# A change to a kernel

A Trainium2 kernel in raw Bass. Each change is traced through the code before it is run; then its result is given, and at the end why.

## The inputs

From the reference program:

~~~python
D_MODEL = 1024
BATCH = 1
SEQ = 256
DEPTH = 2
GRID_W = 64
HEAD_DIM = 64
Q_BLOCK = 128
NORM_EPS = 1e-6
NEG_INF = -1e30
ROPE_THETA = 500000.0
PARTIAL_ROPE_DIM = HEAD_DIM // 4
GQA_Q_HEADS = 8
GQA_KV_HEADS = 2
GQA_GROUP = GQA_Q_HEADS // GQA_KV_HEADS
AXIAL_THETA = 10000.0
MLA_HEADS = 8
MLA_Q_RANK = 256
MLA_KV_RANK = 128
MLA_NOPE_DIM = 64
MLA_ROPE_DIM = 32
MLA_V_DIM = 64
MLA_ROPE_THETA = 10000.0
AB_SPLITS = (GQA_Q_HEADS * HEAD_DIM,
             GQA_Q_HEADS * HEAD_DIM + GQA_KV_HEADS * HEAD_DIM,
             GQA_Q_HEADS * HEAD_DIM + 2 * GQA_KV_HEADS * HEAD_DIM,
             GQA_Q_HEADS * HEAD_DIM + 2 * GQA_KV_HEADS * HEAD_DIM + MLA_Q_RANK,
             GQA_Q_HEADS * HEAD_DIM + 2 * GQA_KV_HEADS * HEAD_DIM + MLA_Q_RANK + MLA_KV_RANK)
AB_IN_WIDTH = AB_SPLITS[-1] + MLA_ROPE_DIM
AB_OUT_WIDTH = GQA_Q_HEADS * HEAD_DIM + MLA_HEADS * MLA_V_DIM
DIL_CONFIGS = ((128, 1), (512, 4), (2048, 16))
DIL_GROUPS = len(DIL_CONFIGS)
D_FF = 3584
def setup_inputs(seed: int = 0) -> dict:
    key = jax.random.key(seed)
    ks = list(jax.random.split(key, 32))
    counter = [0]
    def nk():
        counter[0] += 1
        return ks[counter[0] - 1]
    def w(shape, fan_in):
        return jax.random.normal(nk(), shape, jnp.float32) * (fan_in ** -0.5)
    def g(shape):
        return 1.0 + 0.05 * jax.random.normal(nk(), shape, jnp.float32)
    D = D_MODEL
    return {
        'x': jax.random.normal(nk(), (BATCH, SEQ, D), jnp.float32),
        'p': jax.random.normal(nk(), (DEPTH, BATCH, SEQ, PLE_DIM), jnp.float32),
        'mix_pre_g': g((DEPTH, D)),
        'mix_post_g': g((DEPTH, D)),
        'ffn_pre_g': g((DEPTH, D)),
        'ffn_post_g': g((DEPTH, D)),
        'ple_w_proj': w((DEPTH, PLE_DIM, D), PLE_DIM),
        'ple_gate_norm_g': g((DEPTH, D)),
        'ple_w_gate': w((DEPTH, D, D), D),
        'ple_post_g': g((DEPTH, D)),
        'ab_w_in': w((N_EVEN, D, AB_IN_WIDTH), D),
        'gqa_q_norm_g': g((N_EVEN, HEAD_DIM)),
        'gqa_k_norm_g': g((N_EVEN, HEAD_DIM)),
        'mla_q_norm_g': g((N_EVEN, MLA_Q_RANK)),
        'mla_w_uq': w((N_EVEN, MLA_Q_RANK, MLA_HEADS * (MLA_NOPE_DIM + MLA_ROPE_DIM)), MLA_Q_RANK),
        'mla_kv_norm_g': g((N_EVEN, MLA_KV_RANK)),
        'mla_w_ukv': w((N_EVEN, MLA_KV_RANK, MLA_HEADS * (MLA_NOPE_DIM + MLA_V_DIM)), MLA_KV_RANK),
        'ab_w_out': w((N_EVEN, AB_OUT_WIDTH, D), AB_OUT_WIDTH),
        'ffn_w_gate': w((N_EVEN, D, D_FF), D),
        'ffn_w_up': w((N_EVEN, D, D_FF), D),
        'ffn_w_down': w((N_EVEN, D_FF, D), D_FF),
        'dil_w_qkv': w((N_ODD, D, DIL_IN_WIDTH), D),
        'dil_w_out': w((N_ODD, DIL_OUT_WIDTH, D), DIL_OUT_WIDTH),
        'moe_w_router': w((N_ODD, D, N_EXPERTS), D),
        'moe_w_gate': w((N_ODD, N_EXPERTS, D, D_FF_EXPERT), D),
        'moe_w_up': w((N_ODD, N_EXPERTS, D, D_FF_EXPERT), D),
        'moe_w_down': w((N_ODD, N_EXPERTS, D_FF_EXPERT, D), D_FF_EXPERT),
    }
def setup_inputs(seed=0):
    import zlib
    import numpy as np
    out = dict(_drawn_inputs(seed))
    spreads = {}
    factors = {}
    for name, (base, spread) in spreads.items():
        noise = np.random.default_rng([zlib.crc32(name.encode()), seed]).standard_normal(out[name].shape)
        drawn = base * np.exp(spread * noise) if base else spread * noise
        out[name] = __import__('jax').numpy.asarray(drawn.astype(out[name].dtype))
    for name, factor in factors.items():
        out[name] = (out[name] * factor).astype(out[name].dtype)
    return out
~~~

## The kernel

This version passes the check below. Parts that the changes do not touch are left out, as marked.

~~~python
from contextlib import ExitStack
import numpy as np
import concourse.bass as bass
from concourse import mybir
P = 128
F32 = mybir.dt.float32
F32R = mybir.dt.float32r
I32 = mybir.dt.int32
ACT = mybir.ActivationFunctionType
ALU = mybir.AluOpType
AX_X = mybir.AxisListType.X
SEQ, D = 256, 1024
T = SEQ // P
KD = D // P
# ... lines 15 to 18 left out
ZQ, ZK, ZV, ZCQ, ZCKV, ZKR, ZW = 0, 512, 640, 768, 1024, 1152, 1184
# ... lines 20 to 32 left out
C_IN, N_IN = 0, KD
C_UQ = C_IN + N_IN
# ... lines 35 to 42 left out
Z_BANKS = ((0, 384), (384, 768), (768, ZW))
# ... lines 44 to 58 left out
TAB_RES = _w
# ... lines 60 to 62 left out
def hybrid_encoder(nc, x, p, mix_pre_g, mix_post_g, ffn_pre_g, ffn_post_g, ple_w_proj, ple_gate_norm_g,
                   ple_w_gate, ple_post_g, ab_w_in, gqa_q_norm_g, gqa_k_norm_g, mla_q_norm_g, mla_w_uq,
                   mla_kv_norm_g, mla_w_ukv, ab_w_out, ffn_w_gate, ffn_w_up, ffn_w_down, dil_w_qkv,
                   dil_w_out, moe_w_router, moe_w_gate, moe_w_up, moe_w_down, tables, out):
    ctx = ExitStack()
    with ctx:
        def sb(name, shape, dt=F32):
            return ctx.enter_context(nc.sbuf_tensor(name, shape, dt))
        def sem(name):
            return ctx.enter_context(nc.semaphore(name))
        ps = ctx.enter_context(nc.psum_tensor("ps", [P, 8, BANK], F32))
# ... lines 74 to 81 left out
        tab = sb("tab", [P, TAB_RES])
# ... lines 83 to 112 left out
        def table(name, *dims):
            a, n = TAB[name]
            return tab[:, a:a + n]
# ... lines 116 to 118 left out
        small = arena[0:51, 4096:4096 + P]
        zqk = carve(T * ZV, 0).rearrange("p (t n) -> p t n", t=T)
        zl = carve(T * (ZW - ZCQ)).rearrange("p (t n) -> p t n", t=T)
# ... lines 122 to 134 left out
        assert MH * SEQ <= T * (ZV + ZW - ZCQ)
# ... lines 136 to 156 left out
        sel = carve(T * P).rearrange("p (t n) -> p t n", t=T)
        selg = carve(T * P).rearrange("p (t n) -> p t n", t=T)
        selT = carve(T * P).rearrange("p (t n) -> p t n", t=T)
        moetab = carve(3 * P)
        tri, ones, iota = (moetab[:, i * P:(i + 1) * P] for i in range(3))
        xr = carve(KD * SEQ).rearrange("p (k n) -> p k n", k=KD)
        xgh = carve(KD * P, 0, 1).rearrange("p (k n) -> p k n", k=KD)
        xgl = carve(KD * P, None, 1).rearrange("p (k n) -> p k n", k=KD)
        mhTh = carve(2 * BANK, None, 1).rearrange("p (b n) -> p b n", b=2)
        mhTl = carve(2 * BANK, None, 1).rearrange("p (b n) -> p b n", b=2)
        pe_rows = carve(T * PD, ARENA - T * PD).rearrange("p (t n) -> p t n", t=T)
        pTh = carve(PK * SEQ, FT * SEQ, 1).rearrange("p (k n) -> p k n", k=PK)
        pTl = carve(PK * SEQ, None, 1).rearrange("p (k n) -> p k n", k=PK)
        tab_in = sem("tab_in")
# ... lines 171 to 177 stand in the diff
        p_in = sem("p_in")
        slot_in = [sem(f"slot_in{i}") for i in range(RAW)]
        whi_ok = sem("whi_ok")
        split_ok = sem("split_ok")
        chunk_used = sem("chunk_used")
        acc_zero = sem("acc_zero")
        mqT_ok = sem("mqT_ok")
        mkT_ok = sem("mkT_ok")
        out_done = sem("out_done")
        dve_step = sem("dve_step")
        act_step = sem("act_step")
        eps_ok = sem("eps_ok")
        gt_tr = sem("gt_tr")
        gt_ok = sem("gt_ok")
        rstd_ok = sem("rstd_ok")
        xn_ok = sem("xn_ok")
        xn_tr = sem("xn_tr")
        xp_ok = sem("xp_ok")
        xh_ok = sem("xh_ok")
        xT_ok = sem("xT_ok")
# ... lines 198 to 210 left out
        z_mm = sem("z_mm")
# ... lines 212 to 268 left out
        for a in range(N_IN):
            chunks.append((kt_rows(ab_w_in[0])[:, a:a + 1, :], 1, ZW))
# ... lines 271 to 280 left out
        for kind, c, half in FFN:
# ... lines 282 to 335 left out
                used(eng, n, rounds)
            else:
                eng.wait_ge(s, count)
        def gates_ready(eng, l, t):
            if l == 0 and t:
                used(eng, C_QKV - 1)
            else:
                eng.wait_ge(pl_mm, 2 * l - (1 if l else 0) + t + 1)
        def hidden_used(eng, r, c):
            used(eng, C_MOE - 1 if c < 2 else C_MOE + FFN_AT["d", c - 2, 1], r)
        def of(x, n):
            return x.unsqueeze(2).to_broadcast([P, x.shape[1], n])
        def bank(b, n=BANK):
            return ps[:, b, 0:n]
# ... lines 350 to 356 stand in the diff
        def probs(u):
            return (probs0 if u < N_U0 else probs1)[:, u % 3, :]
        def oT_before(u):
            return u // 2 if u < N_U0 else N_U0 // 2 + (u - N_U0) // 4
        def o_bank(u):
            return 4 + oT_before(u) % 2
# ... lines 363 to 369 stand in the diff
            def expert_loads(e, r):
                for j, (kind, c, half) in enumerate(FFN):
                    source = ffn_source(kind, c, half, *[w[e] for w in experts_w])
                    load(sp, C_MOE + j, *source, r)
            with sp.Fori(0, NE) as e:
                expert_loads(e, e)
            for i, source in enumerate(ple_source(1)):
                load(sp, C_MOE + i, *source, NE)
            for t in range(T):
                sp.wait_ge(h_ok, 2 * 5 + t + 1)
                sp.dma_start(out.rearrange("b (p t) d -> p t (b d)", t=T)[:, t, :], h[:, t, :]).then_inc(out_done, 16)
            sp.wait_ge(out_done, 16 * T)
        @block.gpsimd
# ... lines 383 to 393 stand in the diff
                pool.dma_start(gb[:, n, :], rows_of(g[0:1, :], D)).then_inc(gb_in[n], 16)
            pool.dma_start(wr[:, :, :], kt_rows(moe_w_router[0])).then_inc(wr_in, 16)
            pool.wait_ge(oT_ok, N_U0 // 2)
            pool.dma_start(pe_rows, p[0, 0].rearrange("(p t) n -> p t n", t=T)).then_inc(p_in, 16)
            pool.wait_ge(h_ok, 2 * 3)
            for n, g in enumerate((mix_post_g, ffn_post_g, ple_post_g)):
                pool.dma_start(gb[:, n, :], rows_of(g[1:2, :], D)).then_inc(gb_in[n], 16)
            pool.wait_ge(d_tr, 10)
            pool.dma_start(mask, tables[:, TAB_MASK:TAB_ALL].rearrange("p (t n) -> p t n", t=T)).then_inc(mask_in, 16)
            pool.wait_ge(oT_ok, N_U0 // 2 + DH // 2)
            pool.dma_start(moetab, tables[:, TAB_MOE:TAB_MASK]).then_inc(moetab_in, 16)
            pool.dma_start(pe_rows, p[1, 0].rearrange("(p t) n -> p t n", t=T)).then_inc(p_in, 16)
            pool.memset(acc, 0.0).then_inc(acc_zero, 1)
        @block.scalar
        def _(act):
            def copy(out, in_, scale=1.0):
                return act.activation(out, in_, ACT.Copy, scale=scale)
            steps = [0]
            def link(ins):
                steps[0] += 1
                ins.then_inc(act_step, 1)
                act.wait_ge(act_step, steps[0])
            def mean_square(scratch, rows, mean):
                return act.activation(scratch, rows, ACT.Square, scale=rows.shape[-1] ** -0.5, accum_out=mean)
            def inverse_root(out, mean, ok):
                link(act.activation(out, mean, ACT.Ln, bias=eps[:, 0:1]))
                act.activation(out, out, ACT.Exp, scale=-0.5).then_inc(ok, 1)
# ... lines 421 to 434 stand in the diff
                    at = (slice(None), slice(4 * half, 4 * half + 4), slice(t * P, (t + 1) * P))
                    upper(xTh[at], product(i, q), xh_ok)
            def post(j, y):
                for t in range(T):
                    output_ready(act, j, t)
                    mean_square(arena[:, t * D:(t + 1) * D], y(t), pss[:, t:t + 1]).then_inc(ysq_ok, 1)
                    act.wait_ge(ysq_ok, 2 * j + t + 1)
                    inverse_root(prstd[:, t:t + 1], pss[:, t:t + 1], prstd_ok)
            def exps(u):
                act.wait_ge(sc_max, u + 1)
                if u < N_U0:
                    if u >= 3:
                        act.wait_ge(pr_tr, u - 2)
                    s = GQA_SCALE if u < N_GQA else MLA_SCALE
                    for t in range(T):
                        last = act.activation(probs(u)[:, t * SEQ:(t + 1) * SEQ],
                                              ps[:, S_BANK[u % 3], t * SEQ:(t + 1) * SEQ], ACT.Exp,
                                              bias=snm[:, u % 3, t:t + 1], scale=s, accum_out=ssum[:, u % 3, t:t + 1])
                else:
                    last = act.activation(probs(u), probs(u), ACT.Exp, bias=snm[:, u % 3, 0:1],
                                          accum_out=ssum[:, u % 3, 0:1])
                last.then_inc(sc_exp, 1)
            def prT(u):
                act.wait_ge(pr_tr, u + 1)
# ... lines 459 to 471 stand in the diff
                act.preload_act_table_set("sigmoid_and_others")
                for t in range(T):
                    gates_ready(act, l, t)
                    act.activation(xn[:, t, :], pair(4 + 2 * t), ACT.Sigmoid).then_inc(pl_gate, 1)
                act.preload_act_table_set("natural_log_exp_and_others")
            def embedding_hi(l):
                act.wait_ge(p_tr, l + 1)
                upper(pTh.rearrange("p k n -> p (k n)"), bank(0), ph_ok)
            def ffn_step(n0, s, kind, c, half, r, f0):
                if kind == "g" and half:
                    for b in range(2):
                        first_or_used(act, f_g, f0 * NFC + c + 1, n0 + s, b, r)
                        if c:
                            act.wait_ge(fp_ok, f0 * 2 * NFC + 2 * c - 1 + b)
                        act.activation(sg[:, 2 * b:2 * b + 2, :].rearrange("p f n -> p (f n)"), bank(b),
                                       ACT.Silu).then_inc(f_silu, 1)
                if kind == "u" and half:
                    if c >= 2:
                        used(act, n0 + FFN_AT["d", c - 2, 1], r)
# ... lines 491 to 501 stand in the diff
                zb = ps[:, 3 * t:3 * t + 3, :]
                copy(zqk[:, t, 0:384], zb[:, 0, 0:384])
                copy(zqk[:, t, 384:ZV], zb[:, 1, 0:ZV - 384])
                copy(zv[:, t, :], zb[:, 1, ZV - 384:384])
                copy(zl[:, t, :], zb[:, 2, 0:ZW - ZCQ]).then_inc(z_ok, 1)
            act.wait_ge(z_ok, T)
            for t in range(T):
                mean_square(xf[:, 1280:1536], zl[:, t, 0:256], hss[:, t, 10:11])
                link(mean_square(xf[:, 1536:1664], zl[:, t, 256:384], hss[:, t, 11:12]))
            for t in range(T):
                act.wait_ge(lp_ok, t + 1)
                upper(latTh[:, :, t * P:(t + 1) * P], lat[:, :, t * P:(t + 1) * P], lh_ok)
            act.wait_ge(hss_ok, 1)
            inverse_root(hrs[:, :, :], hss[:, :, :], hrs_ok)
            act.wait_ge(hrs_ok, 1)
            ahead(C_UQ + 2)
            for t in range(T):
                first_or_used(act, up_mm, 1, C_UQ, t)
                copy(qm[:, t, :, :].rearrange("p h n -> p (h n)").rearrange("p (b n) -> p b n", b=2),
                     ps[:, 2 * t:2 * t + 2, 0:384], hrs[:, t, 10:11]).then_inc(up_ok, 1)
            ahead(C_UKV + 2)
            act.wait_ge(qk_tr, 3)
            for t in range(T):
                first_or_used(act, up_mm, 2, C_UKV, t)
                kv = pair(4 + 2 * t).rearrange("p (h n) -> p h n", h=MH)
                copy(km[:, t, :, 0:MN], kv[:, :, 0:MN], hrs[:, t, 11:12])
                copy(vm[:, t, :, :], kv[:, :, MN:], hrs[:, t, 11:12]).then_inc(up_ok, 1)
            ahead(C_UKV + 3)
            for b in range(4):
                act.wait_ge(m_tr, b + 1)
                copy(qmT[0:MQ, 2 * b:2 * b + 2, :].rearrange("p h n -> p (h n)"), ps[0:MQ, b, :]).then_inc(mqT_ok, 1)
            attention(0, N_U0, 2)
# ... lines 534 to 539 stand in the diff
                if step == ("d", NFC - 1, 0):
                    embedding_hi(0)
                    act.preload_act_table_set("natural_log_exp_and_others")
            post(1, lambda t: pair(4 + 2 * t))
            pre(2)
            ahead(C_QKV + 1)
            ple(0)
            post(2, lambda t: xn[:, t, :])
            pre(3)
            for c in range(9):
                g, kind = divmod(c, 3)
                n = C_QKV + 2 * c + 1
                ahead(n + 2)
                for t in range(T):
                    first_or_used(act, dz_mm, c + 1, n, t)
# ... lines 555 to 564 left out
            ahead(C_MOE + 1)
            pre(4)
# ... lines 567 to 576 left out
            def expert(r):
                for j, (kind, c, half) in enumerate(FFN):
                    chunk_hi(act, C_MOE + j + 2, r)
                    if (kind, half) == ("g", 1):
                        used(act, C_MOE + j, r)
                        act.wait_ge(m_h, r * NFC + c + 1)
                        act.activation(msg, bank(0), ACT.Silu).then_inc(m_silu, 1)
# ... lines 584 to 586 left out
                        hidden_hi(r, NFC - 1)
                for half in range(2):
                    if half:
                        used(act, C_MOE + N_FFN - 1, r)
                    else:
                        act.wait_ge(m_y, r + 2)
                    act.wait_ge(m_sc, r * 4 + 1)
                    copy(ysb[:, half * BANK:(half + 1) * BANK], bank(4 + half)).then_inc(m_ysb, 1)
                for s in (f_silu, fh_ok):
                    act.sem_inc(s, 2 * NFC)
            def full_expert(r):
                act.wait_ge(m_xg, r * 2 + 3)
                for s, step in enumerate(FFN):
                    chunk_hi(act, C_MOE + s + 2, r)
                    ffn_step(C_MOE, s, *step, r, r + 1)
# ... lines 602 to 607 stand in the diff
                many = act.value_load(fulli[0:1, bass.ds(e, 1)], min_val=0, max_val=1)
                with act.If(many > 0):
                    full_expert(e)
                with act.If(many < 1):
                    expert(e)
                gathered_hi(e + 1)
            act.wait_ge(m_xg, 2 * NE + 3)
            embedding_hi(1)
            act.preload_act_table_set("natural_log_exp_and_others")
            post(4, lambda t: acc[:, t, :])
            pre(5)
            for i in range(2, N_PLE):
                chunk_hi(act, C_MOE + i, NE)
            ple(1)
            post(5, lambda t: xn[:, t, :])
        @block.vector
        def _(dve):
            steps = [0]
            def link(ins):
                steps[0] += 1
                ins.then_inc(dve_step, 1)
                dve.wait_ge(dve_step, steps[0])
# ... lines 630 to 640 stand in the diff
                    at = (slice(None), slice(4 * half, 4 * half + 4), slice(t * P, (t + 1) * P))
                    lower(xTl[at], product(i, q), xTh[at], xT_ok)
                for q in range(4):
                    t, half = divmod(q, 2)
                    dve.wait_ge(xn_tr, 4 * i + q + 1)
                    a = GAIN[kind] + KD * l + 4 * half
                    dve.tensor_tensor(product(i, q), bank(PRE_BANK[i] + q).rearrange("p (k n) -> p k n", k=4),
                                      of(gT[:, a:a + 4], P), ALU.mult).then_inc(xp_ok, 1)
                    if q and i != 4:
                        rest(q - 1)
                if i == 4:
                    return rest
                rest(3)
            def post(j, y):
                g, l = j % 3, j // 3
# ... lines 656 to 662 left out
            def rotate(out, rows_, cos, sin, half, a, b):
                dve.tensor_tensor(a, rows_, cos, ALU.mult)
                lo, hi = slice(0, half), slice(half, 2 * half)
# ... lines 666 to 676 left out
                    if u >= N_U0 + 3:
                        dve.wait_ge(pr_tr, u - 2)
                    link(dve.tensor_tensor_reduce(out=probs(u), in0=bank(S_BANK[b]), in1=mask[:, u % T, :],
                                                  scale=HD ** -0.5, scalar=-3e38, op0=ALU.add, op1=ALU.max,
                                                  accum_out=smax[:, b, 0:1]))
                    dve.tensor_scalar(snm[:, b, 0:1], smax[:, b, 0:1], -1.0, None, ALU.mult).then_inc(sc_max, 1)
            def normalise(u):
                b = u % 3
                dve.wait_ge(sc_exp, u + 1)
                n = T if u < N_U0 else 1
                link(dve.reciprocal(srec[:, b, 0:n], ssum[:, b, 0:n]))
                w = BANK // n
                for t in range(n):
                    q = dve.tensor_scalar(probs(u)[:, t * w:(t + 1) * w], probs(u)[:, t * w:(t + 1) * w],
# ... lines 691 to 703 stand in the diff
            def embedding_lo(l):
                dve.wait_ge(ph_ok, l + 1)
                lower(pTl.rearrange("p k n -> p (k n)"), bank(0), pTh.rearrange("p k n -> p (k n)"), pT_ok)
            def ple(l):
                if l == 0:
                    ahead(C_QKV + 1)
                else:
                    for i in range(2, N_PLE):
                        chunk_lo(dve, C_MOE + i, NE)
                for t in range(T):
                    dve.wait_ge(pl_gate, 2 * l + t + 1)
                    dve.tensor_tensor(xn[:, t, :], pair(2 * t), xn[:, t, :], ALU.mult).then_inc(y_ok, 1)
            def ffn_step(n0, s, kind, c, half, r, f0):
                if kind == "u" and half:
                    for b in range(2):
                        dve.wait_ge(f_silu, f0 * 2 * NFC + 2 * c + b + 1)
                        first_or_used(dve, f_u, f0 * NFC + c + 1, n0 + s, b, r)
                        if c:
                            dve.wait_ge(f_h, f0 * 2 * NFC + 2 * c)
                        dve.tensor_tensor(hp[:, 2 * b:2 * b + 2, :].rearrange("p f n -> p (f n)"),
                                          sg[:, 2 * b:2 * b + 2, :].rearrange("p f n -> p (f n)"),
                                          bank(2 + b), ALU.mult).then_inc(fp_ok, 1)
                    for b in range(2):
                        dve.wait_ge(fh_ok, f0 * 2 * NFC + 2 * c + b + 1)
                        at = (slice(None), c % 2, slice(2 * b, 2 * b + 2), slice(None))
                        lower(hTl[at], hp[:, 2 * b:2 * b + 2, :], hTh[at], f_h)
            for s in (m_sel, m_xgp, m_xg, m_h, m_ht, m_sT, m_acc):
                dve.sem_inc(s, 1)
            dve.memset(eps[:, :], EPS).then_inc(eps_ok, 1)
            dve.memset(posm[:, :, JOBS - 1:], -1.0)
# ... lines 734 to 739 stand in the diff
            axS = table("axS").rearrange("p (t a f n) -> p t a f n", t=T, a=2, f=2)
            for i in range(2):
                dve.tensor_tensor(rot[:, 2 * i, :, :], axC, grow[:, i:i + 1, :].to_broadcast([P, T, HD]), ALU.mult)
                rv = rot[:, 2 * i + 1, :, :].rearrange("p t (a f n) -> p t a f n", a=2, f=2)
                gv = grow[:, i, :].rearrange("p (a f n) -> p a f n", a=2, f=2)
                for t in range(T):
# ... lines 746 to 752 stand in the diff
                dve.tensor_tensor(lat[:, :, t * P:(t + 1) * P], bank(6 + t, 3 * P).rearrange("p (k n) -> p k n", k=3),
                                  of(gT[:, 48:51], P), ALU.mult).then_inc(lp_ok, 1)
            dve.wait_ge(z_ok, T)
            sq = xf[:, 0:T * ZV].rearrange("p (t n) -> p t n", t=T)
            link(dve.tensor_tensor(sq, zqk, zqk, ALU.mult))
            for t in range(T):
                q = dve.tensor_reduce(hss[:, t, 0:10], sq[:, t, :].rearrange("p (h n) -> p h n", h=10), AX_X, ALU.add)
            link(q)
            dve.tensor_scalar(hss[:, :, 0:10], hss[:, :, 0:10], 1.0 / HD, None, ALU.mult).then_inc(hss_ok, 1)
            for t in range(T):
                dve.wait_ge(lh_ok, t + 1)
                at = (slice(None), slice(None), slice(t * P, (t + 1) * P))
                lower(latTl[at], lat[at], latTh[at], lat_ok)
            ahead(C_UQ + 2)
            sa, sb_ = probs0[:, 0, :], probs0[:, 1, :]
            for t in range(T):
                for first, heads, i in ((ZQ, NQ, 0), (ZK, NKV, 1)):
                    n = heads * HD
                    src = zqk[:, t, first:first + n]
# ... lines 772 to 794 left out
            ahead(C_UKV + 2)
# ... lines 796 to 811 left out
            ahead(C_UKV + 3)
# ... lines 813 to 816 left out
            ahead(C_FFN + 1)
            post(0, lambda t: pair(4 + 2 * t))
            pre(1)
            for s, step in enumerate(FFN):
                ahead(C_FFN + s + 2)
# ... lines 822 to 825 left out
            pre(2)
            ple(0)
            post(2, lambda t: xn[:, t, :])
            pre(3)
# ... lines 830 to 838 left out
            for c in range(9):
                g, kind = divmod(c, 3)
                ahead(C_QKV + 2 * c + 3)
# ... lines 842 to 853 left out
            ahead(C_MOE + 1)
            rest = pre(4)
# ... lines 856 to 890 left out
            def select(r):
                dve.wait_ge(m_ga, r * 2 + 1)
                dve.wait_ge(m_st, r + 1)
                for t in range(T):
                    at, w = posm[:, t, bass.ds(r, 1)], gate[:, t, bass.ds(r, 1)]
                    dve.tensor_scalar(sel[:, t, :], iota, at, None, ALU.is_equal)
                    q = dve.tensor_scalar(selg[:, t, :], iota, at, w, ALU.is_equal, ALU.mult)
                q.then_inc(m_sel, 1)
            def gathered(r):
# ... lines 900 to 905 left out
                for half in range(2):
                    dve.wait_ge(m_xgh, r * 2 + half + 2)
                    at = (slice(None), slice(4 * half, 4 * half + 4), slice(None))
                    lower(xgl[at], xgp[at], xgh[at], m_xg)
# ... lines 910 to 977 left out
            pre(5)
# ... lines 979 to 981 left out
        def _(pe):
            def mm(out_, lhsT, rhs, start, stop):
                return pe.matmul(out_, lhsT, rhs, start=start, stop=stop)
            def pre(i):
                for t in range(T):
                    pe.wait_ge(xn_ok, 2 * i + t + 1)
                    for half in range(2):
                        for k in range(4):
                            a = (4 * half + k) * P
                            q = pe.transpose(ps[:, PRE_BANK[i] + 2 * t + half, k * P:(k + 1) * P], xn[:, t, a:a + P], ident)
                        q.then_inc(xn_tr, 1)
            def mm3(out_, lhsT, rhs, start, stop):
                (lh, ll), (rh, rl) = lhsT, rhs
                pe.matmul(out_, lh, rl, start=start, stop=False, skip_group_check=True)
                pe.matmul(out_, lh, rh, start=False, stop=False, skip_group_check=True)
# ... lines 997 to 1002 stand in the diff
                for t in range(T):
                    for j, (a, b) in enumerate(banks):
                        for k in range(tiles):
                            q = mm3(ps[:, starts[t] + j, 0:b - a], lhs(k, t), at(w, k, slice(a, b)),
                                    first and k == 0, last and k == tiles - 1)
                    if done is not None and t == 0:
                        q.then_inc(done, 1)
                q.then_inc(chunk_used, 1)
            xT = (xTh, xTl)
            HALVES = ((0, BANK), (BANK, D))
            def lhs_of(base):
                return lambda k, t: at(xT, base + k, slice(t * P, (t + 1) * P))
            def scores(u):
                b = u % 3
                if u >= 3:
                    pe.wait_ge(sc_exp, u - 2)
                if u < N_U0:
                    hh, o = u % 8, 64 * (u % 2)
                    for t in range(T):
                        cols = slice(t * P, (t + 1) * P)
# ... lines 1023 to 1027 left out
                else:
                    hh, t = divmod(u - N_U0, T)
                    o, own = 64 * (hh % 2), slice(t * P, (t + 1) * P)
# ... lines 1031 to 1060 left out
            def attention(first, n):
                for i in range(n + 3):
                    if i < n:
                        scores(first + i)
                    if i >= 3:
                        values(first + i - 3)
                    if 2 <= i < n + 2:
                        transposes(first + i - 2)
            def embedding_T(l):
                pe.wait_ge(p_in, 16 * (l + 1))
                for k in range(PK):
                    for t in range(T):
                        q = pe.transpose(ps[:, 0, k * SEQ + t * P:k * SEQ + (t + 1) * P], pe_rows[:, t, k * P:(k + 1) * P], ident)
                q.then_inc(p_tr, 1)
            def embedding(l, n0, rounds=0):
                pe.wait_ge(pT_ok, l + 1)
                w = chunk(pe, n0, PK, D, rounds)
                for t in range(T):
                    for j, (a, b) in enumerate(HALVES):
                        for k in range(PK):
                            q = mm3(ps[:, 2 * t + j, :], at((pTh, pTl), k, slice(t * P, (t + 1) * P)),
# ... lines 1082 to 1091 stand in the diff
                                        at(w, k, slice(a, b)), i == 0 and k == 0, i == 3 and k == 1)
                        if i == 3 and (l or t == 0):
                            q.then_inc(pl_mm, 1)
                    if i < 3 or l == 0:
                        q.then_inc(chunk_used, 1)
            def ffn_step(n0, s, kind, c, half, r, f0, banks, done):
                n = n0 + s
                if kind == "d":
                    if half == 0:
                        pe.wait_ge(f_h, f0 * 2 * NFC + 2 * c + 2)
                    rows_by(n, 2, D, HALVES, banks[0], lambda k, t: at((hTh, hTl), c % 2, 2 * half + k, slice(t * P, (t + 1) * P)),
                            c == 0 and half == 0, c == NFC - 1 and half == 1,
                            done if c == NFC - 1 and half == 1 else None, r, banks[1])
                    return
                if half == 0 and c:
                    pe.wait_ge(f_silu if kind == "g" else fp_ok, f0 * 2 * NFC + 2 * c)
                w = chunk(pe, n, 4, FC, r)
                for f in range(FT):
                    for k in range(4):
                        q = mm3(ps[:, (0 if kind == "g" else 2) + f // 2, (f % 2) * SEQ:(f % 2 + 1) * SEQ],
                                at(w, k, slice(f * P, (f + 1) * P)), at(xT, 4 * half + k),
                                half == 0 and k == 0 and f % 2 == 0, half == 1 and k == 3)
                    if f == 1 and half:
                        q.then_inc(f_g if kind == "g" else f_u, 1)
                q.then_inc(chunk_used, 1)
            for s in (m_ga, m_st, m_t, m_y, m_sc):
                pe.sem_inc(s, 1)
            pe.wait_ge(tab_in, 16)
# ... lines 1120 to 1128 stand in the diff
                    q = pe.transpose(ps[:, 6 + t, k * P:(k + 1) * P], zl[:, t, k * P:(k + 1) * P], ident)
                q.then_inc(lat_tr, 1)
            pe.wait_ge(lat_ok, T)
            lat_parts = (latTh, latTl)
            rows_by(C_UQ, 2, MH * MQ, ((0, 384), (384, 768)), 0, lambda k, t: at(lat_parts, k, slice(t * P, (t + 1) * P)),
                    True, True, up_mm)
            rows_by(C_UKV, 1, MH * 2 * HD, HALVES, 4, lambda k, t: at(lat_parts, 2, slice(t * P, (t + 1) * P)),
                    True, True, up_mm)
            pe.wait_ge(qk_ok, 1)
            pe.wait_ge(up_ok, T)
            for t in range(T):
                for c in range(4):
                    q = pe.transpose(ps[:, t, c * P:(c + 1) * P], qr[:, t, c * P:(c + 1) * P], ident)
                q.then_inc(qk_tr, 1)
            for j in range(NKV):
                for t in range(T):
                    q = pe.transpose(ps[:, 2, (T * j + t) * P:(T * j + t + 1) * P], kr[:, t, j, :, :].rearrange("p u n -> p (u n)"), ident)
            q.then_inc(qk_tr, 1)
            pe.wait_ge(qkT_ok, 3)
            pe.wait_ge(up_ok, 2 * T)
            pe.wait_ge(mrow_ok, 1)
            for src, b0 in ((qm, 0), (km, 4)):
                for b in range(4):
                    for hh in (0, 1):
                        for t in range(T):
                            q = pe.transpose(ps[0:MQ, b0 + b, hh * SEQ + t * P:hh * SEQ + (t + 1) * P], src[:, t, 2 * b + hh, :], ident)
                    q.then_inc(m_tr, 1)
            pe.wait_ge(mqT_ok, 4)
            pe.wait_ge(mkT_ok, 4)
            attention(0, N_U0)
            pe.wait_ge(oT_ok, N_U0 // 2)
# ... lines 1160 to 1167 stand in the diff
                ffn_step(C_FFN, s, *step, 0, 0, (4, 6), y_ok)
            embedding(0, C_PLE0)
# ... lines 1170 to 1182 stand in the diff
                            q = mm3(ps[:, 2 * (c % 2) + t, :], at(xT, 4 * half + k, slice(t * P, (t + 1) * P)),
                                    at(w, k, slice(0, FC)), half == 0 and k == 0, half == 1 and k == 3)
                        if t == 0 and half:
                            q.then_inc(dz_mm, 1)
                    q.then_inc(chunk_used, 1)
                if c and (c - 1) % 3 < 2:
                    qi = 2 * ((c - 1) // 3) + (c - 1) % 3
                    pe.wait_ge(dr_ok, qi + 1)
                    for t in range(T):
                        if qi >= 2:
                            pe.wait_ge(dT_ok, 2 * qi - 3 + t)
                        for k in range(4):
                            a = (qi % 2) * 512 + k * P
                            q = pe.transpose(ps[:, 4 + 2 * (qi % 2) + t, k * P:(k + 1) * P], xn[:, t, a:a + P], ident)
# ... lines 1197 to 1201 left out
            for a in range(N_DOUT):
                rows_by(C_DOUT + a, 2, D, HALVES, 4, lhs_of(2 * a), a == 0, a == N_DOUT - 1, y_ok if a == N_DOUT - 1 else None)
            pre(4)
# ... lines 1205 to 1235 left out
            def expert(r):
                for j, (kind, c, half) in enumerate(FFN):
# ... lines 1238 to 1242 left out
                    if kind == "d":
# ... lines 1244 to 1248 left out
                        for j2, (a, b) in enumerate(HALVES):
                            for k in range(2):
                                q = mm3(ps[:, 4 + j2, :], at((mhTh, mhTl), c % 2, slice((2 * half + k) * P, (2 * half + k + 1) * P)),
                                        at(w, k, slice(a, b)), c == 0 and half == 0 and k == 0,
# ... lines 1253 to 1255 left out
                    else:
# ... lines 1257 to 1261 left out
                        for k in range(4):
                            q = mm3(bank(0 if kind == "g" else 1), at((xgh, xgl), 4 * half + k), at(w, k, slice(0, FC)),
# ... lines 1264 to 1300 left out
            pe.wait_ge(xT_ok, 4 * 4 + 4)
# ... lines 1302 to 1310 left out
            pre(5)
            embedding_gate(1, C_MOE, NE)
def tables_of_shapes():
# ... lines 1314 to 1320 left out
    def put(at, v):
        v = np.asarray(v, f).reshape(P, -1)
        out[:, at:at + v.shape[1]] = v
# ... lines 1324 to 1343 left out
INS = ["x", "p", "mix_pre_g", "mix_post_g", "ffn_pre_g", "ffn_post_g", "ple_w_proj", "ple_gate_norm_g",
       "ple_w_gate", "ple_post_g", "ab_w_in", "gqa_q_norm_g", "gqa_k_norm_g", "mla_q_norm_g", "mla_w_uq",
       "mla_kv_norm_g", "mla_w_ukv", "ab_w_out", "ffn_w_gate", "ffn_w_up", "ffn_w_down", "dil_w_qkv",
# ... lines 1347 to 1361 left out
~~~

## The check

Each version is built for the chip and then run in the instruction-level simulator with its race detector on. The run must end, and the outputs must be finite and agree with the reference within bounds. A version can fail by a data race, a semaphore race, a deadlock, NaN or inf, wrong values, a read of memory that it has not written, or a refusal by the build. The simulator fills memory that was never written with NaN and refuses most reads of bytes that still belong to an earlier tile.

## Change 1, to the kernel above

~~~diff
--- before.py
+++ after.py
@@ -171,7 +171,7 @@
         gain_in = sem("gain_in")
         grow_in = sem("grow_in")
         wr_in = sem("wr_in")
-        x_in = sem("x_in")
+        x_in = [sem(f"x_in{t}") for t in range(T)]
         gb_in = [sem(f"gb_in{i}") for i in range(3)]
         mask_in = sem("mask_in")
         moetab_in = sem("moetab_in")
@@ -350,7 +350,7 @@
         def pair(b):
             return ps[:, b:b + 2, :].rearrange("p b n -> p (b n)")
         GAIN = {"mix": 0, "ffn": 16, "ple": 32, "mla": 48}
-        PRE_BANK = (0, 0, 4, 0, 0, 4)
+        PRE_BANK = (4, 4, 4, 4, 0, 4)
         PRE = [("mix", 0), ("ffn", 0), ("ple", 0), ("mix", 1), ("ffn", 1), ("ple", 1)]
         N_GQA, N_U0, N_U = NQ, NQ + MH, NQ + MH + T * DH
         S_BANK, T_BANK = (0, 1, 6), (2, 3)
@@ -363,7 +363,10 @@
         block = ctx.enter_context(nc.Block())
         @block.sync
         def _(sp):
-            sp.dma_start(h[:, :, :], x.rearrange("b (p t) d -> p t (b d)", t=T)).then_inc(x_in, 16)
+            for t in range(T):
+                sp.dma_start(h[:, t, :], x.rearrange("b (p t) d -> p t (b d)", t=T)[:, t, :]).then_inc(x_in[t], 16)
+                if t == 0:
+                    sp.dma_start(tab[:, :], tables[:, 0:TAB_RES]).then_inc(tab_in, 16)
             for n, (source, tiles, width) in enumerate(chunks):
                 load(sp, n, source, tiles, width)
             experts_w = [w.rearrange("a e (k p) n -> (a e) p k n", p=P) for w in (moe_w_gate, moe_w_up, moe_w_down)]
@@ -383,11 +386,6 @@
         def _(pool):
             def rows_of(vec, n):
                 return vec.to_broadcast([P, n])
-            for vec, a in ((mix_pre_g, 0), (ffn_pre_g, 16), (ple_gate_norm_g, 32)):
-                pool.dma_start(small[a:a + 16, :], vec.rearrange("i (k n) -> (i k) n", n=P)).then_inc(gain_in, 16)
-            pool.dma_start(small[48:50, :], mla_q_norm_g.rearrange("i (k n) -> (i k) n", n=P)).then_inc(gain_in, 16)
-            pool.dma_start(small[50:51, :], mla_kv_norm_g).then_inc(gain_in, 16)
-            pool.dma_start(tab[:, :], tables[:, 0:TAB_RES]).then_inc(tab_in, 16)
             pool.dma_start(grow[:, 0, :], rows_of(gqa_q_norm_g, HD)).then_inc(grow_in, 16)
             pool.dma_start(grow[:, 1, :], rows_of(gqa_k_norm_g, HD)).then_inc(grow_in, 16)
             for n, g in enumerate((mix_post_g, ffn_post_g, ple_post_g)):
@@ -421,14 +419,15 @@
             ahead = Ahead(chunk_hi, act)
             def upper(out, in_, ok):
                 copy(out, in_).then_inc(ok, 1)
-            def pre(i):
+            def pre(i, between=lambda: None):
                 for t in range(T):
                     if i == 0:
-                        act.wait_ge(x_in, 16)
+                        act.wait_ge(x_in[t], 16)
                     else:
                         act.wait_ge(h_ok, 2 * (i - 1) + t + 1)
                     link(mean_square(xn[:, t, :], h[:, t, :], ss[:, t:t + 1]))
                     inverse_root(rstd[:, t:t + 1], ss[:, t:t + 1], rstd_ok)
+                between()
                 for q in range(4):
                     t, half = divmod(q, 2)
                     act.wait_ge(xp_ok, 4 * i + q + 1)
@@ -459,13 +458,13 @@
                 act.wait_ge(pv_mm, u)
                 copy(prT_buf, bank(T_BANK[u % 2])).then_inc(prT_ok, 1)
             def attention(first, n, per):
-                for i in range(n + 3):
+                for i in range(n + 4):
+                    if 3 <= i < n + 3:
+                        prT(first + i - 3)
                     if i < n:
                         exps(first + i)
-                    if 2 <= i < n + 2:
-                        prT(first + i - 2)
-                    if i >= 3 and (i - 3) % per == per - 1:
-                        u = first + i - 3
+                    if i >= 4 and (i - 4) % per == per - 1:
+                        u = first + i - 4
                         act.wait_ge(pv_mm, u + 1)
                         upper(xTh[:, (u - first) // per, :], bank(o_bank(u), SEQ), oh_ok)
             def ple(l):
@@ -491,11 +490,15 @@
                     for b in range(2):
                         act.wait_ge(fp_ok, f0 * 2 * NFC + 2 * c + b + 1)
                         upper(hTh[:, c % 2, 2 * b:2 * b + 2, :], hp[:, 2 * b:2 * b + 2, :], fh_ok)
+            for vec, a in ((mix_pre_g, 0), (ffn_pre_g, 16), (ple_gate_norm_g, 32)):
+                act.dma_start(small[a:a + 16, :], vec.rearrange("i (k n) -> (i k) n", n=P)).then_inc(gain_in, 16)
+            act.dma_start(small[48:50, :], mla_q_norm_g.rearrange("i (k n) -> (i k) n", n=P)).then_inc(gain_in, 16)
+            act.dma_start(small[50:51, :], mla_kv_norm_g).then_inc(gain_in, 16)
             for s in (m_silu, m_hth, m_ysb, m_xgh):
                 act.sem_inc(s, 1)
             act.preload_act_table_set("natural_log_exp_and_others")
             act.wait_ge(eps_ok, 1)
-            pre(0)
+            pre(0, lambda: ahead(C_IN))
             ahead(C_UQ + 1)
             for t in range(T):
                 first_or_used(act, z_mm, 1, C_UQ - 1, t)
@@ -534,6 +537,7 @@
             ahead(C_FFN + 1)
             post(0, lambda t: pair(4 + 2 * t))
             pre(1)
+            act.preload_act_table(ACT.Silu)
             for s, step in enumerate(FFN):
                 ahead(C_FFN + s + 2)
                 ffn_step(C_FFN, s, *step, 0, 0)
@@ -602,6 +606,7 @@
                 act.sem_inc(m_silu, NFC)
                 act.sem_inc(m_hth, NFC)
                 act.sem_inc(m_ysb, 2)
+            act.preload_act_table(ACT.Silu)
             gathered_hi(0)
             act.wait_ge(r_cnt, 1)
             with act.Fori(0, NE) as e:
@@ -630,11 +635,12 @@
             ahead = Ahead(chunk_lo, dve)
             def lower(out, whole, hi, ok):
                 dve.tensor_tensor(out, whole, hi.bitcast(F32), ALU.subtract).then_inc(ok, 1)
-            def pre(i):
+            def pre(i, between=lambda: None):
                 kind, l = PRE[i]
                 for t in range(T):
                     dve.wait_ge(rstd_ok, 2 * i + t + 1)
                     dve.tensor_scalar(xn[:, t, :], h[:, t, :], rstd[:, t:t + 1], None, ALU.mult).then_inc(xn_ok, 1)
+                between()
                 def rest(q):
                     t, half = divmod(q, 2)
                     dve.wait_ge(xh_ok, 4 * i + q + 1)
@@ -691,13 +697,13 @@
                                           srec[:, b, t:t + 1], None, ALU.mult)
                 q.then_inc(pr_ok, 1)
             def attention(first, n, per):
-                for i in range(n + 3):
+                for i in range(n + 4):
                     if i < n:
                         maxes(first + i)
                     if 1 <= i <= n:
                         normalise(first + i - 1)
-                    if i >= 3 and (i - 3) % per == per - 1:
-                        u = first + i - 3
+                    if i >= 4 and (i - 4) % per == per - 1:
+                        u = first + i - 4
                         dve.wait_ge(oh_ok, oT_before(u) + 1)
                         tile = (u - first) // per
                         lower(xTl[:, tile, :], bank(o_bank(u), SEQ), xTh[:, tile, :], oT_ok)
@@ -734,6 +740,8 @@
             dve.memset(gate[:, :, JOBS - 1:], 0.0)
             dve.wait_ge(gt_tr, 1)
             link(dve.tensor_copy(gT[:, :], bank(7, 51)))
+            pre(0, lambda: ahead(C_IN))
+            ahead(C_IN + 4)
             dve.wait_ge(tab_in, 16)
             dve.wait_ge(grow_in, 32)
             axC = table("axC").rearrange("p (t n) -> p t n", t=T)
@@ -746,7 +754,6 @@
                     for f in range(2):
                         q = dve.tensor_tensor(rv[:, t, :, f, :], axS[:, t, :, f, :], gv[:, :, 1 - f, :], ALU.mult)
             link(q)
-            pre(0)
             ahead(C_UQ + 1)
             for t in range(T):
                 dve.wait_ge(lat_tr, t + 1)
@@ -997,6 +1004,8 @@
                 return pe.matmul(out_, ll, rh, start=False, stop=stop, skip_group_check=True)
             def at(parts, *index):
                 return tuple(x[(slice(None),) + index] for x in parts)
+            def normalised(i, t, k):
+                pe.wait_ge(xT_ok, 4 * i + 2 * t + k // 4 + 1)
             def rows_by(n, tiles, width, banks, b0, lhs, first, last, done=None, r=0, b1=None):
                 w = chunk(pe, n, tiles, width, r)
                 starts = (b0, b0 + len(banks) if b1 is None else b1)
@@ -1082,10 +1091,11 @@
                                     at(w, k, slice(a, b)), k == 0, k == PK - 1)
                 q.then_inc(chunk_used, 1)
             def embedding_gate(l, n0, rounds=0):
-                pe.wait_ge(xT_ok, 4 * (3 * l + 2) + 4)
                 for i in range(4):
                     w = chunk(pe, n0 + 1 + i, 2, D, rounds)
                     for t in range(T):
+                        if i == 0:
+                            normalised(3 * l + 2, t, 4)
                         for j, (a, b) in enumerate(HALVES):
                             for k in range(2):
                                 q = mm3(ps[:, 4 + 2 * t + j, :], at(xT, 2 * i + k, slice(t * P, (t + 1) * P)),
@@ -1120,9 +1130,14 @@
             pe.wait_ge(gain_in, 16 * 5)
             pe.transpose(ps[:, 7, 0:51], small, tab[0:51, 0:51]).then_inc(gt_tr, 1)
             pre(0)
-            pe.wait_ge(xT_ok, 4)
+            def first_rows(n):
+                def lhs(k, t):
+                    if n % 4 == 0:
+                        normalised(0, t, n)
+                    return at(xT, n, slice(t * P, (t + 1) * P))
+                return lhs
             for n in range(N_IN):
-                rows_by(n, 1, ZW, Z_BANKS, 0, lhs_of(n), n == 0, n == N_IN - 1, z_mm if n == N_IN - 1 else None)
+                rows_by(n, 1, ZW, Z_BANKS, 0, first_rows(n), n == 0, n == N_IN - 1, z_mm if n == N_IN - 1 else None)
             for t in range(T):
                 pe.wait_ge(z_ok, t + 1)
                 for k in range(3):
@@ -1160,8 +1175,9 @@
             for a in range(N_ABOUT):
                 rows_by(C_ABOUT + a, 2, D, HALVES, 4, lhs_of(2 * a), a == 0, a == N_ABOUT - 1, y_ok if a == N_ABOUT - 1 else None)
             pre(1)
-            pe.wait_ge(xT_ok, 4 * 1 + 4)
             for s, step in enumerate(FFN):
+                if s < 2:
+                    normalised(1, T - 1, 4 * s)
                 if step == ("d", NFC - 1, 0):
                     pe.wait_ge(f_silu, 2 * NFC)
                     embedding_T(0)
@@ -1170,13 +1186,14 @@
             pre(2)
             embedding_gate(0, C_PLE0)
             pre(3)
-            pe.wait_ge(xT_ok, 4 * 3 + 4)
             for c in range(9):
                 g, kind = divmod(c, 3)
                 for half in range(2):
                     n = C_QKV + 2 * c + half
                     w = chunk(pe, n, 4, FC)
                     for t in range(T):
+                        if c == 0:
+                            normalised(3, t, 4 * half)
                         if c >= 2 and half == 0:
                             pe.wait_ge(dz_ok, 2 * c - 3 + t)
                         for k in range(4):
~~~

### Trace

1. Hunks in order.
 - `x_in` becomes a list of T=2 semaphores.
 - `PRE_BANK` goes from (0,0,4,0,0,4) to (4,4,4,4,0,4): pre(0), pre(1), pre(3) move from banks 0-3 to 4-7.
 - sp loads `h` in two DMAs; the `tab` load moves from pool to sp.
 - pool loses five gain DMAs and the `tab` DMA; act issues the gain DMAs.
 - act `pre` gets per-t `x_in` and a `between` hook.
 - act `attention`: prT(i-3) now precedes exps(i), `xTh` copies move to i-4, n+4 trips.
 - Act: pre(0) with `ahead(C_IN)`, two `preload_act_table(ACT.Silu)`.
 - dve: same hook, same attention shift, pre(0) moved before the `rot` tables, `ahead(C_IN + 4)` added.
 - pe: `normalised` replaces whole waits on `xT_ok` in embedding_gate, z, FFN and QKV.

2. Loads. `h[:, t, :]` is written under `x_in[t]`; act waits `x_in[t]` at 16 with one DMA per semaphore, so 16 is the full count. dve reads `h` only after `rstd_ok`, which follows act's read. `tab` still gives `tab_in` 16, waited by pe before its first transpose and by dve before `table("axC")`. The gain DMAs total 5*16=80 and pe waits `16 * 5`, the only full sum, so no partial landing passes. All three changed queues carry plain, non-casting copies, which the Trainium skill allows on SP and ACT. Closed.

3. Bank 7 in pre(0). The gain transpose writes `ps[:, 7, 0:51]`; q=3 of pre(0) now also writes bank 7. Can it overwrite the gains before dve copies them? pe needs `xn_ok` >= 2 for t=1. dve raises `xn_ok` only after `link(dve.tensor_copy(gT[:, :], bank(7, 51)))`, and link waits for that copy's completion on `dve_step`. Moving pre(0) directly behind it keeps that. Closed by the link.

4. z against pre(0). Z_BANKS has 3 entries, so t=0 uses banks 0-2 and t=1 uses 3-5. Pre(0) uses 4,5 for t=0 and 6,7 for t=1. First trip n=0: t=0 waits `xT_ok` >= 1 and writes banks 0-2, unused by pre. t=1 waits 0+2+0+1=3: `lower` of q=0,1,2 has completed. Each such lower follows, through `xp_ok` and act's `xh_ok`, the dve read of bank 4+q. So banks 4 and 5 are drained before z writes them. n=4: t=0 waits 2, t=1 waits 4. n=7 adds no wait and needs none. The operand slice for n<4 is half 0 of tile t, covered by q=2t; for n>=4 half 1, covered by q=2t+1. The latent transposes into 6+t come after `z_ok`, thus after `xT_ok` 4. The start flag is set at n=0 in each bank, clearing bits left by the transposes. Closed.

5. Does `between` deadlock? act: both mean squares and `rstd_ok`, then chunk work up to C_IN=0, then waits on `xp_ok`. dve: both `xn`, then its part of the same chunk, then `xn_tr`. dve's chunk work can need act's, which stands after `rstd_ok` only; act's needs the sp load of the first slot. pe's transposes need only `xn_ok`. No edge returns. `ahead(C_IN + 4)` on dve follows all of pre(0); act's matching `ahead(C_UQ + 1)` also follows its pre(0), and pe's z trips need at most `xT_ok` 4, already given. The body of Ahead is left out; its calls stay monotone.

6. `rot` now is computed after pre(0). Its writer sits on dve, its left-out readers likely too, and `link(q)` still stands after the last write. It was live across pre(0) and z before, so sharing with those buffers would already have destroyed it. Closed.

7. pre(1) in banks 4-7. These held y from C_ABOUT: `pair(4 + 2 * t)`. pe writes 4+2t only after `xn_ok` 2+t+1, which follows `h_ok` of tile t, the result of post(0). dve's pre(1) also comes after all of post(0). FFN step 0 waits `normalised(1, 1, 0)` = 4+2+0+1 = 7, so q=0..2, both tiles of half 0, are ready; step 1 waits 8. Gate and up write banks 0-3, no longer used by pre(1), last used by attention whose results fed y. The down step writes 4-7 after `f_h`, which stems from silu after step 1, thus after `xT_ok` 8. Closed.

8. Gate of ple(0): t=0 waits 4*2+0+1+1=10, banks 4,5, whose q=0,1 have been read; t=1 waits 12, banks 6,7. Both halves of tile t are covered. For l=1: 22 and 24 with pre(5) in bank 4. Closed.

9. pre(3) in banks 4-7. Earlier content is the gate, read by sigmoid; dve waits `pl_gate` for both tiles in ple(0), before post(2) and pre(3). QKV c=0: waits 13 (t=0), 15 (t=1), then 14, 16 for half 1; it writes banks 0 and 1, whose embedding product was read by ple(0). The later transposes into 4-7 need `dr_ok`, after dve finished pre(3). One new overlap: `dz_mm` of c=0 t=0 can fire at `xT_ok` 15, so act may copy bank 0 while `lower` of q=3 still reads product(3,3). The destination of that copy and `product` are left out; no printed line shows a clash. For t=1 `used` implies 16.

10. Attention order. pe at trip j: scores(j), values(j-3), transposes(j-2). act trip i: prT(i-3), exps(i). Trip 3: prT(0) needs transposes(0) at pe trip 2, which needs the normalise of exps(0); pe trip 3 opens with scores(3), needing exps(0). Then exps(3) needs maxes(3) and `pr_tr` >= 1: given. Middle trip 8: prT(5) needs transposes(5) and values(4), both in pe trip 7; those need exps(5) and prT(4), done in earlier act trips. exps(8) needs scores(8), which needs exps(5). dve trip 8: maxes(8), normalise(7), then with per=2 lower for u=4 is skipped as 4%2=0; trip 9 takes u=5 and waits act's trip 9, whose exps(9) needs only maxes(9), already earlier on dve.

11. Last trips, n=16: prT runs i=3..18, u=0..15; the copy at i=19 takes u=15. Both counts are complete. o_bank reuse: group g ends at u=2g+1 and is drained in trip 2g+5; group g+2 starts values at pe trip 2g+7. Draining needs pe only up to trip 2g+5, so no cycle. prT_buf is guarded by `pv_mm >= u`; probs by `pr_tr`. With per=4 the gap is larger. Closed.

12. Table preloads: the Trainium skill says Copy sits in every set, so the copies between are unharmed, and Ln/Exp phases restore their set by the printed preload. Whether the builder has `preload_act_table` is not shown; its sibling is in use.

13. Weighing: every new bank sharing is closed by `xT_ok`, `xn_ok` or a link, and the attention shift has no cycle. The riskiest access is z's t=1 write to banks 4 and 5 during pre(0), closed by `normalised(0, t, n)` at 3. The left-out destination in step 9 is the remaining doubt. The forecast is that the version passes.

Verdict before the run: it passes the check (chance of passing: 82 in 100).

### Result

The version passed the check.

## Why change 1 passed

A near version failed with a data race:

~~~text
PsumBankConflict: PSUM bank conflict (core 0): PE WRITE(ps) and the earlier DVE READ(ps) both use PSUM bank 2, partitions 0-31, and nothing orders them: the earlier instruction is DVE instruction #11 and engine PE is only synchronized with DVE instructions through #10.
Prior Instruction I-2123 : DVE TensorTensor wait:S[xn_tr]>=3 out=[dt.float32@arena_set+1024:[[10752, 128], [1, 512]]] in=[dt.float32@ps_set+1024:[[4096, 128], [1, 512]], dt.float32@gT_set:[[51, 128], [1, 4], [0, 128]]] op=AluOpType.mult  update:S[xp_ok]++1
[cut]
~~~

From that version to this one:

~~~diff
--- before.py
+++ after.py
@@ -351,5 +351,5 @@
             return ps[:, b:b + 2, :].rearrange("p b n -> p (b n)")
         GAIN = {"mix": 0, "ffn": 16, "ple": 32, "mla": 48}
-        PRE_BANK = (0, 0, 4, 0, 0, 4)
+        PRE_BANK = (4, 4, 4, 4, 0, 4)
         PRE = [("mix", 0), ("ffn", 0), ("ple", 0), ("mix", 1), ("ffn", 1), ("ple", 1)]
         N_GQA, N_U0, N_U = NQ, NQ + MH, NQ + MH + T * DH
@@ -1095,6 +1095,6 @@
                     w = chunk(pe, n0 + 1 + i, 2, D, rounds)
                     for t in range(T):
-                        if i % 2 == 0:
-                            normalised(3 * l + 2, t, 2 * i)
+                        if i == 0:
+                            normalised(3 * l + 2, t, 4)
                         for j, (a, b) in enumerate(HALVES):
                             for k in range(2):
~~~

The easiest place to break is the first z trip, which now starts before pre(0) is finished. With n=0, `normalised(0, t, n)` waits `xT_ok` >= 1 for t=0 and >= 3 for t=1. The t=0 matmuls write banks 0-2 and the t=1 matmuls banks 3-5.

DVE issues product 0, product 1, `rest(0)`, product 2, `rest(1)`, product 3, `rest(2)`. So `xT_ok` 1 covers the product reads of q=0 and q=1 only.

With `PRE_BANK[0]` at 0, q=2 reads bank 2. The message shows that: a DVE TensorTensor waiting `xn_tr` >= 3 reads `ps_set+1024`, DVE instruction #11, while PE is synchronized only through #10, likely `rest(0)`'s lower.

`PRE_BANK = (4, 4, 4, 4, 0, 4)` puts q=0..3 in banks 4-7. Banks 0-2 are then free for t=0, and t=1's wait for 3 covers every product read, banks 4 and 5 included. The first version kept banks 0-3 safe with `pe.wait_ge(xT_ok, 4)`.

The embedding_gate hunk is likely not the cause: the near version's waits 9 and 11 already follow the product reads of banks 4-5 and 6-7.

The rule, PSUM ordering per bank and 32 partitions, stands in the message and in the Trainium skill's PSUM page.

The trace in hindsight. The forecast was right. Step 4 decided it: 1 and 3 at n=0, banks 0-2 apart from pre(0)'s 4-7, and banks 4 and 5 drained before t=1 writes; those numbers recount. Step 10 is false in "exps(9) needs only maxes(9)": exps(9) also waits `pr_tr` >= 7, from transposes(6) in pe trip 8. That in turn needs normalise(6), in dve trip 7, so no cycle follows. Step 5 rested on the left-out Ahead body, step 9 on an unseen copy destination, and step 12 on an unseen `preload_act_table`; the pass settles these for the build and simulator. On a chip: not run.

To carry over. When a whole-stage wait is split into per-tile waits, list for each early matmul which PSUM banks it writes and whether the reduced count covers every earlier read of those banks, not only its own operands.
